# A change to a kernel

A Trainium2 kernel in raw Bass for eight cores. Each change is traced through the code before it is run; then its result is given, and at the end why.

## The inputs

From the reference program:

~~~python
D_MODEL = 2048
BATCH = 1
SEQ = 256
DEPTH = 1
GRID_W = 64
NA_HEADS = 16
NA_HEAD_DIM = 64
NA_WIDTH = NA_HEADS * NA_HEAD_DIM
NA_WIN_R = 8
NA_WIN_C = 16
GLA_HEADS = 4
GLA_DK = D_MODEL // (2 * GLA_HEADS)
GLA_DV = D_MODEL // GLA_HEADS
GLA_K = GLA_HEADS * GLA_DK
GLA_V = GLA_HEADS * GLA_DV
GLA_GATE_RANK = 16
GLA_TAU = 16.0
GLA_CHUNK = 64
PEER_HEADS = 8
PEER_NKEYS = 128
PEER_N = PEER_NKEYS * PEER_NKEYS
PEER_DKEY = 256
PEER_TOPK = 16
PEER_BLOCK = 128
PLE_DIM = 256
LN_EPS = 1e-5
DEEPNORM_ALPHA = (2.0 * DEPTH) ** 0.25
DEEPNORM_BETA = (8.0 * DEPTH) ** -0.25
IN_SPLITS = (NA_WIDTH, NA_WIDTH, NA_WIDTH, GLA_K, GLA_K, GLA_V, GLA_V, GLA_GATE_RANK, GLA_GATE_RANK, D_MODEL, D_MODEL)
IN_WIDTH = sum(IN_SPLITS)
IN_SPLIT_POINTS = tuple(int(c) for c in np.cumsum(IN_SPLITS)[:-1])
kernel_name = 'hybrid_natten_gla_peer_encoder'
_drawn_inputs = setup_inputs
def setup_inputs(seed: int = 0) -> dict:
    key = jax.random.key(seed)
    ks = jax.random.split(key, 25)
    def nrm(k, shape, scale):
        return jax.random.normal(k, shape, jnp.float32) * scale
    L, D = DEPTH, D_MODEL
    return {
        'x': nrm(ks[0], (BATCH, SEQ, D), 1.0),
        'p': nrm(ks[1], (L, BATCH, SEQ, PLE_DIM), 1.0),
        'ln_emb_g': 1.0 + nrm(ks[2], (D,), 0.02),
        'ln_emb_b': nrm(ks[3], (D,), 0.02),
        'w_in': nrm(ks[4], (L, D, IN_WIDTH), D ** -0.5),
        'b_in': nrm(ks[5], (L, IN_WIDTH), 0.01),
        'na_rpb': nrm(ks[6], (L, NA_HEADS, 2 * NA_WIN_R - 1, 2 * NA_WIN_C - 1), 0.1),
        'gla_gk_up_f': nrm(ks[7], (L, GLA_GATE_RANK, GLA_K), GLA_GATE_RANK ** -0.5),
        'gla_gk_bias_f': nrm(ks[8], (L, GLA_K), 0.01),
        'gla_gk_up_b': nrm(ks[9], (L, GLA_GATE_RANK, GLA_K), GLA_GATE_RANK ** -0.5),
        'gla_gk_bias_b': nrm(ks[10], (L, GLA_K), 0.01),
        'gla_norm_g': 1.0 + nrm(ks[11], (L, GLA_DV), 0.02),
        'w_proj_a': nrm(ks[12], (L, NA_WIDTH, D), NA_WIDTH ** -0.5),
        'w_proj_b': nrm(ks[13], (L, GLA_V, D), GLA_V ** -0.5),
        'w_out': nrm(ks[14], (L, D, D), DEEPNORM_BETA * D ** -0.5),
        'ln_a_g': 1.0 + nrm(ks[15], (L, D), 0.02),
        'ln_a_b': nrm(ks[16], (L, D), 0.02),
        'peer_wq': nrm(ks[17], (L, D, PEER_HEADS * PEER_DKEY), D ** -0.5),
        'peer_sub_keys': nrm(ks[18], (L, PEER_HEADS, 2, PEER_NKEYS, PEER_DKEY // 2), (PEER_DKEY // 2) ** -0.5),
        'peer_u': nrm(ks[19], (L, PEER_N, D), D ** -0.5),
        'peer_v': nrm(ks[20], (L, PEER_N, D), DEEPNORM_BETA),
        'w_ple': nrm(ks[21], (L, PLE_DIM, D), DEEPNORM_BETA * PLE_DIM ** -0.5),
        'w_ple_gate': nrm(ks[22], (L, D, D), D ** -0.5),
        'ln_b_g': 1.0 + nrm(ks[23], (L, D), 0.02),
        'ln_b_b': nrm(ks[24], (L, D), 0.02),
    }
def setup_inputs(seed=0):
    import zlib
    import numpy as np
    out = dict(_drawn_inputs(seed))
    spreads = {}
    factors = {'b_in': 2.969,
     'na_rpb': 2.956,
     'gla_gk_bias_f': 8.0,
     'gla_gk_bias_b': 8.0,
     'gla_norm_g': 3.68,
     'ln_b_g': 2.88,
     'ln_b_b': 2.837}
    for name, (base, spread) in spreads.items():
        noise = np.random.default_rng([zlib.crc32(name.encode()), seed]).standard_normal(out[name].shape)
        drawn = base * np.exp(spread * noise) if base else spread * noise
        out[name] = jnp.asarray(drawn.astype(out[name].dtype))
    for name, factor in factors.items():
        out[name] = (out[name] * factor).astype(out[name].dtype)
    return out
~~~

## The kernel

This version passes the check below. Parts that the changes do not touch are left out, as marked.

~~~python
from contextlib import ExitStack
import concourse.bass as bass
from concourse import mybir
CORES = 8
P = 128
D = 2048
T = 256
OWN = T // CORES
KC = D // P
FOLD = P // OWN
FW = D // FOLD
BLOCKS = T // P
NA_HEADS, NA_DIM, GRID_W, WIN_R, WIN_C = 16, 64, 64, 8, 16
NA_W = NA_HEADS * NA_DIM
GLA_HEADS, DK, DV, RANK, TAU = 4, 256, 512, 16, 16.0
GLA_K = GLA_HEADS * DK
KB = GLA_K // P
PEER_HEADS, NKEYS, TOPK = 8, 128, 16
HP = 2 * PEER_HEADS
SLOTS = PEER_HEADS * TOPK * OWN // P
PLE = 256
EPS = 1e-5
ALPHA = 2.0 ** 0.25
# ... lines 24 to 30 stand in the diff
C_GQ, C_GK = 3 * NA_W, 3 * NA_W + GLA_K
C_GV = C_GK + GLA_K
C_GG = C_GV + D
C_LR = C_GG + D
C_GA = C_LR + 2 * RANK
C_GB = C_GA + D
RING = 9
TILE = D
# ... lines 39 to 42 left out
TILES_OF = {"gq": 8, "nq": 8, "gk": 8, "nk": 8, "nv": 8, "gg": KC, "ga": KC, "gb": KC, "gv": KC, "pa": NA_W // P,
# ... lines 44 to 47 left out
def _stream():
    lights = [(m, k) for m in SPREAD for k in range(TILES_OF[m])]
    heavies = [(m, k) for m in HEAVY for k in range(TILES_OF[m])]
    order, done, share = [], 0, 0
# ... lines 52 to 56 left out
    for at, tile in ((2, ("rank", 0)), (4, ("up", 0)), (8, ("up", 1))):
        order.insert(at, tile)
    return order
STREAM = _stream()
AT = {tile: n for n, tile in enumerate(STREAM)}
DONE = {m: AT[m, n - 1] + 1 for m, n in TILES_OF.items()}
GATHERS = len(STREAM)
ROWS_RING = 6
# ... lines 65 to 72 stand in the diff
         ["pq_t", "key_scores", "b_sum", "b_var"])
SHORT_AT = {name: n for n, name in enumerate(SHORT)}
FOLDED = ["a_g", "a_b", "b_g", "b_b", "norm", "gg", "ga", "gb", "gv", "q"]
K_IDENT = 0
K_GROUP = K_IDENT + P
K_SAME = K_GROUP + P
K_TOKEN = K_SAME + P
K_MASK = K_TOKEN + OWN
# ... lines 81 to 88 stand in the diff
V_NV = V_NK + KB
V_RANK = V_NV + KB
V_COLS = V_RANK + 1
class Line:
    def __init__(self, eng, sem, nop=False):
        self.eng, self.sem, self.n, self.nop = eng, sem, 0, nop
    def step(self, ins):
        self.n += 1
        ins.then_inc(self.sem, 1)
        self.eng.wait_ge(self.sem, self.n)
        if self.nop:
            self.eng.nop(nofuse=True)
def encoder_layer(nc, x_in, consts, vectors, folded, na_bias, w_in, w_rank, decay_up,
# ... lines 102 to 104 left out
    with ExitStack() as ctx:
        def sb(name, cols, dt=F32):
            return ctx.enter_context(nc.sbuf_tensor(name, [P, cols], dt))
        def sem(name):
            return ctx.enter_context(nc.semaphore(name))
        ring = sb("weight_ring", RING * TILE)
        const = sb("constants", K_COLS)
        vec = sb("vector_table", V_COLS)
        fold = sb("folded_tables", 3 * FW)
        xn = sb("x_normed", BLOCKS * D)
        h_t = sb("h_features", KC * T)
        logs = sb("decay_logs", 2 * BLOCKS * GLA_K)
        decay = sb("decays", 2 * KB * DECAY_W)
        k_t = sb("keys_by_feature", KB * T)
        bias = sb("na_bias_table", 4 * NEAR)
        gq = sb("gla_q", DK)
        nq = sb("na_q", 256)
        gq_t = sb("gla_q_t", DK)
        nq_t = sb("na_q_t", 256)
        att = sb("gla_att", BLOCKS * P)
        att_b = sb("gla_att_back", BLOCKS * P)
        rank_t = sb("rank_t", T)
        y_t = sb("na_out_t", KB * OWN)
        row_sums = sb("att_row_sums", P)
        group_sums = sb("att_group_sums", P)
        h_own = sb("h_own", FW)
# ... lines 131 to 162 left out
        na_s = logs[:, 2 * NA_W:2 * NA_W + 4 * NEAR]
        na_pt = logs[:, 3 * NA_W:3 * NA_W + 5 * P]
        key_t = xn[:, 0:HP * NKEYS]
        rows = xn[:, D:2 * D]
# ... lines 167 to 187 left out
        def bank(n, a=0, b=FW, p0=0, p1=P):
            return ps[p0:p1, n * FW + a:n * FW + b]
# ... lines 190 to 193 left out
        iota = const[:, K_IOTA:K_IOTA + TOPK]
        iota_all = const[:, K_IOTA:K_IOTA + P]
        iota_tile = const[:, K_IOTA:K_IOTA + SLOTS]
        place = const[:, K_PLACE:K_PLACE + P]
        def mask(d):
# ... lines 199 to 207 stand in the diff
        def column(at):
            return vec[:, at:at + 1]
        def slot(pos, a=0, b=TILE, p0=0, p1=P):
            s = pos % RING * TILE
            return ring[p0:p1, s + a:s + b]
# ... lines 213 to 221 left out
        landed = [sem(f"tile_landed_{n}") for n in range(RING)]
        gathered = [sem(f"rows_gathered_{n}") for n in range(RING)]
        x_landed = [sem(f"x_landed_{n}") for n in range(2 * BLOCKS)]
        ident_landed, fold_landed, tables_landed, own_landed, keys_landed = (sem(n) for n in (
            "ident_landed", "folded_landed", "tables_landed", "own_landed", "keys_landed"))
        tile_used, hidden_done, rows_used = sem("tile_used"), sem("hidden_done"), sem("rows_used")
        consts_set = sem("consts_set")
        dve_line, act_line, top_line = sem("dve_line"), sem("act_line"), sem("top_line")
        emb_var, emb_std, emb_shift = sem("emb_var"), sem("emb_std"), sem("emb_shift")
        normed = [sem("normed_0"), sem("normed_1")]
# ... lines 232 to 237 stand in the diff
        heavy_act, heavy_dve = sem("all_tokens_taken_act"), sem("all_tokens_taken_dve")
        att_ready, sums_ready, shift_ready = sem("att_ready"), sem("row_sums_ready"), sem("att_shift_ready")
        gg_sig, a_sig, b_sig, rms_done = (sem(n) for n in ("gla_gate_sig", "sig_a_ready", "sig_b_ready", "rms_done"))
        na_max, na_exp, na_probs = sem("na_max"), sem("na_exp"), sem("na_probs")
        gains_done = sem("gains_done")
        merged, ln_square, h2_ready, out_ready = (sem(n) for n in (
            "merged", "ln_square", "h2_ready", "out_ready"))
        ple_sig, rest_ready, gates_shifted, gates_exp = (sem(n) for n in (
            "ple_sig", "residual2_ready", "gates_shifted", "gates_exp"))
        experts_ready, gelu_done, weights_ready = sem("experts_ready"), sem("gelu_done"), sem("expert_weights_ready")
        picks_coded, counted, held_ready, held_turned = (sem(n) for n in (
            "picks_coded", "experts_counted", "experts_held", "held_turned"))
        held_taken, picks_turned, picks_taken, ranked = (sem(n) for n in (
            "held_taken", "picks_turned", "picks_taken", "experts_ranked"))
        ranks_split, looked_up, lookup_taken, placed = (sem(n) for n in (
            "ranks_split", "ranks_looked_up", "lookup_taken", "picks_placed"))
        listed, once_ready, weights_placed, weights_moved = (sem(n) for n in (
            "experts_listed", "experts_once_ready", "weights_placed", "weights_moved"))
        out_stored = sem("out_stored")
        def short_bank(name):
            return 6 + SHORT_AT[name] % 2
        def wait_short(eng, name):
            eng.wait_ge(short_done, SHORT_AT[name] + 1)
        def wait_short_taken(eng, name):
            n = SHORT_AT[name]
            eng.wait_ge(short_taken[n % 2], n // 2 + 1)
# ... lines 264 to 267 left out
        def short_free(pe, name):
            n = SHORT_AT[name]
            emitted.append(name)
            assert len(emitted) == n + 1
            if n >= 2:
                pe.wait_ge(short_taken[n % 2], n // 2)
        block = ctx.enter_context(nc.Block())
        @block.sync
        def _(sp):
            def source(m, k):
                whole = {"pa": w_proj_a, "pb": w_proj_b, "wo": w_out, "wq": peer_wq, "pg": w_ple_gate, "ple": w_ple}
                if m in whole:
                    return slot(AT[m, k]), whole[m][k * P:(k + 1) * P, :]
# ... lines 281 to 288 stand in the diff
                for half in range(2):
                    a = tt * D + half * (D // 2)
                    sp.dma_start(xn[:, a:a + D // 2],
                                 x_in[2 * tt + half]).then_inc(x_landed[2 * tt + half], 16)
            for r in range(4):
                sp.dma_start(fold[32 * r:32 * r + FOLD, :], folded[r]).then_inc(fold_landed, 16)
            for pos, (m, k) in enumerate(STREAM):
                if (m, k) == ("up", 0):
                    sp.dma_start(const[:, K_SAME:K_COLS], consts[:, K_SAME:K_COLS]).then_inc(tables_landed, 16)
                if pos >= RING:
                    sp.wait_ge(tile_used, pos - RING + 1)
                dst, src = source(m, k)
                sp.dma_start(dst, src).then_inc(landed[pos % RING], 16)
            sp.wait_ge(out_ready, 1)
            sp.dma_start(out, tmp[:]).then_inc(out_stored, 16)
            sp.wait_ge(out_stored, 16)
        @block.gpsimd
        def _(pool):
# ... lines 307 to 312 stand in the diff
            for n in range(2 * SLOTS):
                g = n % SLOTS
                if n < SLOTS:
                    if n < ROWS_RING:
# ... lines 317 to 338 left out
        def _(pe):
            def mm(dst, lhs, rhs, start, stop):
                return pe.matmul(dst, lhs, rhs, start=start, stop=stop, skip_group_check=True)
# ... lines 342 to 344 left out
            def arrive(pos):
                pe.wait_ge(landed[pos % RING], 16 * (pos // RING + 1))
# ... lines 347 to 354 left out
            pe.wait_ge(feat_act, 4)
            pe.wait_ge(feat_dve, 4)
            pe.wait_ge(fold_landed, 16 * 4)
            pe.wait_ge(consts_set, 1)
# ... lines 359 to 366 stand in the diff
                    pe.wait_ge(rank_taken, 1)
                else:
# ... lines 369 to 378 stand in the diff
            def blocks_of(t):
                return lambda c: lambda k: t[:, k % 4 * P + k // 4 * OWN:k % 4 * P + (k // 4 + 1) * OWN]
            def light(m, k, lhs, table):
                pos, b = AT[m, k], LIGHT_BANK[m]
                wide = m not in ("gq", "nq")
                width = FW if wide else FW // 2
# ... lines 385 to 393 left out
                arrive(pos)
                last = k == TILES_OF[m] - 1
                for j in range(per):
                    for c in range(FOLD):
                        a = j * (D // 2) + c * width
# ... lines 399 to 404 stand in the diff
                    n = list(HEAVY).index(m)
                    if n > 0:
                        pe.wait_ge(heavy_act, n)
                        pe.wait_ge(heavy_dve, n)
# ... lines 409 to 429 stand in the diff
                short_free(pe, name)
# ... lines 431 to 448 stand in the diff
                    for kb in range(2):
                        for h in range(GLA_HEADS):
                            a = (d * KB + 2 * h + kb) * DECAY_W
                            ins = mm(bank(b, d * T, (d + 1) * T, OWN * h, OWN * (h + 1)), decay[:, a + T:a + T + OWN],
                                     decay[:, a:a + T], kb == 0, kb == 1)
                ins.then_inc(short_done, 1)
            def att_turned():
                wait_short_taken(pe, "att")
# ... lines 457 to 462 left out
                ins.then_inc(short_done, 1)
            def att_row_sums():
# ... lines 465 to 468 left out
                ins.then_inc(short_done, 1)
            def att_of_h(n):
# ... lines 471 to 477 left out
                ins.then_inc(short_done, 1)
            def own_rows():
# ... lines 480 to 485 left out
                ins.then_inc(short_done, 1)
            def short_table(job, name):
                short_free(pe, job)
                spread(bank(short_bank(job)), name).then_inc(short_done, 1)
            def na_scores(e):
# ... lines 491 to 493 left out
                wait_short_taken(pe, "nq_t")
# ... lines 495 to 501 left out
                ins.then_inc(short_done, 1)
            def na_turn(jb):
# ... lines 504 to 516 left out
                ins.then_inc(short_done, 1)
            def na_values():
# ... lines 519 to 535 left out
                ins.then_inc(short_done, 1)
# ... lines 537 to 560 left out
            def rank_experts():
                pe.wait_ge(held_ready, 1)
                mm(bank(0, P, 2 * P), held, ident_b, True, True).then_inc(held_turned, 1)
                pe.wait_ge(held_taken, 1)
                mm(bank(0, 2 * P, 3 * P), held_t, above, True, False)
                mm(bank(0, 2 * P, 3 * P), above, total, False, True).then_inc(ranked, 1)
            def look_up():
                pe.wait_ge(ranks_split, 1)
                pe.wait_ge(picks_taken, OWN // 4)
                for n in range(OWN // 4):
                    if n >= 3:
                        pe.wait_ge(lookup_taken, n - 2)
                    for t in range(4):
                        dst = bank(1 + n % 3, t * P, (t + 1) * P)
# ... lines 575 to 590 left out
            def add_groups(name, col):
                short_free(pe, name)
                mm(bank(short_bank(name), 0, 1), same, small[:, col:col + 1], True, True).then_inc(short_done, 1)
# ... lines 594 to 598 left out
            def repeat_rows(c):
# ... lines 600 to 602 left out
                mm(bank(short_bank(name)), same[r, :], h2[r, :], True, True).then_inc(short_done, 1)
            def key_scores():
# ... lines 605 to 613 left out
                ins.then_inc(short_done, 1)
            def gq_turned():
                wait_light_taken(pe, "gq")
                turn("gq_t", gq, 2)
            def nq_turned():
                wait_light_taken(pe, "nq")
                turn("nq_t", nq, 2)
            def o_turned():
                wait_light_taken(pe, "gv")
                turn("o_t", tmp, 4)
            def pq_turned():
                wait_light_taken(pe, "wq")
# ... lines 626 to 633 stand in the diff
            after[first].append(gla_att)
            after[first + 1].append(att_turned)
            after[first + 2].append(own_rows)
            after[first + 5].append(att_row_sums)
            for n in range(KC // 4):
                after[first + 6 + n].append(lambda n=n: att_of_h(n))
            after[first + 10].append(lambda: short_table("norm", "norm"))
            first = AT["nk", 7] + 3
# ... lines 642 to 644 left out
            first = AT["nv", 7] + 2
# ... lines 646 to 708 left out
        def _(act):
            line = Line(act, act_line)
            def taken(name, ins):
                ins.then_inc(short_taken[SHORT_AT[name] % 2], 1)
# ... lines 713 to 716 left out
            for tt in range(BLOCKS):
                act.wait_ge(emb_var, tt + 1)
                act.activation(ln_sd[:, 2 * tt:2 * tt + 1], ln_mv[:, 2 * tt + 1:2 * tt + 2], ACT.Sqrt,
                               bias=eps[:]).then_inc(emb_std, 1)
                if tt == 0:
                    act.wait_ge(emb_shift, 1)
                    act.activation(xn[:, 0:D], xn[:, 0:D], ACT.Identity, scale=ln_sd[:, 1:2],
                                   bias=ln_shift[:]).then_inc(normed[0], 1)
            act.wait_ge(ident_landed, 32)
            for g in range(4):
                act.wait_ge(turned, g + 1)
                for c in (4 * g, 4 * g + 1):
                    ins = act.activation(h_t[:, c * T:(c + 1) * T], bank(c // 2, c % 2 * T, (c % 2 + 1) * T), ACT.Identity,
# ... lines 730 to 737 stand in the diff
                act.activation(logs_abs[:, d * half:(d + 1) * half], ps[:, 0:half], ACT.Abs).then_inc(z_abs, 1)
            act.wait_ge(z_abs, 2)
            for d in range(2):
                v = logs_abs[:, d * half:(d + 1) * half]
                ins = act.activation(v, v, ACT.Exp, scale=-1.0)
            line.step(ins)
            for d in range(2):
                v = logs_abs[:, d * half:(d + 1) * half]
                act.activation(v, v, ACT.Ln, bias=1.0).then_inc(log_done, 1)
            def take_light(m, dst, func, scale=1.0, width=FW):
                act.wait_ge(tile_used, DONE[m])
# ... lines 749 to 764 stand in the diff
                    o = fb % 2 * T
                    ins = act.activation(dst[:, fb * step:fb * step + tokens], bank(fb // 2, o, o + tokens),
                                         ACT.Identity, bias=column(at + fb))
                ins.then_inc(heavy_act, 1)
            copy_short("nq_t", nq_t[:], 0, 256)
            take_light("gg", tmp[:], ACT.Sigmoid).then_inc(gg_sig, 1)
# ... lines 771 to 788 left out
            act.activation(small[:, 5:6], small[:, 4:5], ACT.Sqrt, bias=eps[:], scale=1.0 / DV).then_inc(rms_done, 1)
            copy_short("o_t", t_a[:])
            act.wait_ge(tile_used, DONE["nv"])
            act.activation(na_v[:, 0:FW], bank(0), ACT.Copy).then_inc(heavy_act, 1)
            copy_short("m_t", t_b[:])
            def norm_spread(x):
                name = f"{x}_var"
                wait_short_taken(act, f"{x}_sum")
                act.activation(tmp[:], cur[:], ACT.Square, bias=small[:, 1:2], accum_out=small[:, 2:3]).then_inc(ln_square, 1)
# ... lines 798 to 809 left out
            act.activation(gate[:], gate[:], ACT.Exp).then_inc(gates_exp, 1)
            for n in range(OWN // 4):
                act.wait_ge(picks_turned, n + 1)
                act.activation(row_t[:, n * FW:(n + 1) * FW], bank(1 + n % 3), ACT.Copy).then_inc(picks_taken, 1)
            act.wait_ge(held_turned, 1)
            act.activation(held_t, bank(0, P, 2 * P), ACT.Copy).then_inc(held_taken, 1)
# ... lines 816 to 822 left out
            act.activation(by_tile[:, 0:16], bank(0).rearrange("p (t g) -> p t g", g=SLOTS), ACT.Copy).then_inc(weights_ready, 1)
            act.activation(small[:, 24:25], eps[:], ACT.Sqrt)
            norm_spread("b")
        @block.vector
        def _(dve):
            line = Line(dve, dve_line)
# ... lines 829 to 834 stand in the diff
                    if q % 2 == 0:
                        dve.wait_ge(x_landed[2 * tt + q // 2], 16)
                    ins = dve.bn_stats(ln_st[:, (tt * 4 + q) * 6:(tt * 4 + q + 1) * 6],
                                       xn[:, tt * D + q * FW:tt * D + (q + 1) * FW])
                line.step(ins)
# ... lines 840 to 842 left out
                if tt == 0:
                    dve.wait_ge(emb_var, 1)
                    dve.scalar_tensor_tensor(out=ln_shift[:], in0=ln_mv[:, 0:1], scalar=-1.0, in1=ln_sd[:, 1:2],
                                             op0=ALU.mult, op1=ALU.mult).then_inc(emb_shift, 1)
                else:
                    dve.wait_ge(emb_var, 2)
                    v = xn[:, tt * D:(tt + 1) * D]
                    dve.tensor_scalar(v, v, ln_mv[:, 2 * tt:2 * tt + 1], ln_sd[:, 2 * tt + 1:2 * tt + 2],
                                      ALU.subtract, ALU.mult).then_inc(normed[1], 1)
            dve.wait_ge(ident_landed, 32)
            for g in range(4):
# ... lines 854 to 857 left out
                ins.then_inc(feat_dve, 1)
            half = BLOCKS * GLA_K
            for d in range(2):
                dve.wait_ge(tile_used, AT["up", d] + 1)
                dve.tensor_scalar(logs[:, d * half:(d + 1) * half], ps[:, 0:half], 0.0, None, ALU.min).then_inc(z_min, 1)
            dve.wait_ge(z_min, 2)
            for d in range(2):
# ... lines 865 to 876 stand in the diff
                dve.wait_ge(tile_used, DONE[m])
                for fb in range(KB // 2, KB):
                    o = fb % 2 * T
                    ins = dve.tensor_scalar(dst[:, fb * step:fb * step + tokens], bank(fb // 2, o, o + tokens),
                                            column(at + fb), None, ALU.add)
# ... lines 882 to 898 left out
            wait_short(dve, "att")
            taken("att", dve.tensor_copy(tmp[:], bank(short_bank("att"))))
            wait_short(dve, "att_t")
# ... lines 902 to 909 left out
            wait_short_taken(dve, "att_t")
            dve.tensor_tensor(att[:], att[:], att_b[:], ALU.add).then_inc(att_ready, 1)
            wait_short(dve, "h_own")
            taken("h_own", dve.tensor_copy(h_own[:], bank(short_bank("h_own"))))
            wait_short(dve, "row_sums")
            taken("row_sums", dve.tensor_copy(row_sums[:], bank(short_bank("row_sums"), 0, P)))
            wait_short_taken(dve, "row_sums")
            p = folded_table("gv")[0]
            g = slice(p, p + FOLD)
            dve.tensor_tensor(group_sums[g, :], row_sums[g, :], group[g, :], ALU.mult).then_inc(sums_ready, 1)
# ... lines 920 to 931 left out
            taken("norm", dve.tensor_tensor(silu[:], silu[:], bank(short_bank("norm")), ALU.mult))
            dve.wait_ge(decayed, 1)
            take_heavy("nk", V_NK, k_t, T, NEAR)
            dve.wait_ge(own_landed, 16 * 2)
# ... lines 936 to 942 stand in the diff
            line.step(dve.tensor_reduce(small[:, 16:20], by_head, AX.X, ALU.max))
            dve.tensor_scalar(small[:, 8:12], small[:, 16:20], -1.0, None, ALU.mult).then_inc(na_max, 1)
            dve.wait_ge(na_exp, 1)
            line.step(dve.reciprocal(small[:, 20:24], small[:, 12:16]))
            dve.tensor_tensor(by_head, by_head, small[:, 20:24].unsqueeze(2).to_broadcast([P, 4, NEAR]),
                              ALU.mult).then_inc(na_probs, 1)
# ... lines 949 to 956 left out
            dve.wait_ge(tile_used, DONE["nv"])
            dve.tensor_copy(na_v[:, FW:NA_W + FAR_V], ps[:, FW:NA_W + FAR_V]).then_inc(heavy_dve, 1)
# ... lines 959 to 961 left out
            shift = vec[:, V_NV:V_NV + KB].rearrange("p (c b) -> p b c", b=2).unsqueeze(3).to_broadcast([P, 2, FOLD, OWN])
# ... lines 963 to 973 left out
            dve.tensor_tensor(cur[:], cur[:], sig_a[:], ALU.add).then_inc(merged, 1)
            def layer_norm(x, n, gain, shift, dst, done):
# ... lines 976 to 985 left out
                dve.scalar_tensor_tensor(out=dst[:], in0=cur[:], scalar=small[:, 7:8], in1=bank(shift),
                                         op0=ALU.mult, op1=ALU.add).then_inc(done, 1)
            dve.wait_ge(tile_used, DONE["wo"])
            wait_short_taken(dve, "h_own")
# ... lines 990 to 1024 left out
            for ab in range(2):
                r = ranks_f[:, ab * 2 * TOPK:(ab + 1) * 2 * TOPK].unsqueeze(2).to_broadcast([P, 2 * TOPK, TOPK])
                top.step(dve.tensor_tensor(matched, r, iota.unsqueeze(1).to_broadcast([P, 2 * TOPK, TOPK]), ALU.is_equal))
                for hh in range(2):
                    at = (2 * hh + ab) * TOPK
# ... lines 1030 to 1033 left out
            dve.scalar_tensor_tensor(out=experts[:], in0=row_col[:, 0:2 * TOPK], scalar=float(NKEYS),
                                     in1=row_col[:, 2 * TOPK:4 * TOPK], op0=ALU.mult, op1=ALU.add).then_inc(experts_ready, 1)
# ... lines 1036 to 1055 left out
            def hold_experts():
# ... lines 1057 to 1059 left out
                dve.tensor_scalar(total, ones[:], small[:, 26:27], None, ALU.mult).then_inc(held_ready, 1)
# ... lines 1061 to 1067 left out
            def take_ranks(n):
# ... lines 1069 to 1071 left out
                for t in range(4):
                    at = 4 * n + t
# ... lines 1074 to 1084 left out
            tiles = by_token(tile_of, 2 * SLOTS)
# ... lines 1086 to 1095 left out
            def take_list():
# ... lines 1097 to 1102 left out
                dve.scalar_tensor_tensor(out=experts_v[:], in0=spare_p, scalar=0.25, in1=rank_p, op0=ALU.add,
                                         op1=ALU.add).then_inc(once_ready, 1)
            code_picks()
            wait_short_taken(dve, f"rows{FOLD - 2}")
            wait_short_taken(dve, f"rows{FOLD - 1}")
# ... lines 1108 to 1113 left out
            def expert_weights():
# ... lines 1115 to 1118 left out
                dve.tensor_tensor(by_token(tile_w, SLOTS), tiles[:, :, SLOTS:2 * SLOTS], spread_by(w_p, SLOTS),
                                  ALU.mult).then_inc(weights_placed, 1)
# ... lines 1121 to 1137 left out
            dve.wait_ge(rows_used, SLOTS)
            ins = dve.scalar_tensor_tensor(out=cur[:], in0=rest[:], scalar=1.0, in1=bank(LIGHT_BANK["y"]),
                                           op0=ALU.mult, op1=ALU.add, accum_out=small[:, 0:1])
            light_out("y", ins)
# ... lines 1142 to 1159 stand in the diff
    c[:, K_SAME:K_SAME + P] = p % OWN == q % OWN
    c[:, K_GROUP:K_GROUP + P] = p % 32 == q // OWN
    c[:, K_TOKEN:K_TOKEN + OWN] = p % OWN == np.arange(OWN)[None]
    c[:, K_IOTA:K_IOTA + P] = q
    k = np.arange(P)
# ... lines 1165 to 1199 stand in the diff
              "gg": b[C_GG:C_GG + D], "ga": b[C_GA:C_GA + D], "gb": b[C_GB:C_GB + D], "gv": b[C_GV:C_GV + D], "q": q}
    folded = np.zeros((4, FOLD, 3 * FW), b.dtype)
    for n, name in enumerate(FOLDED):
        folded[n % 4, :, n // 4 * FW:(n // 4 + 1) * FW] = tables[name].reshape(FOLD, FW)
    tiles = []
    for m, at in IN_COLS.items():
# ... lines 1206 to 1224 stand in the diff
    dr = kr[None] - qr[:, None] + WIN_R - 1
# ... lines 1226 to 1232 stand in the diff
    import numpy as np
    import concourse.bacc as bacc
    from concourse.bass_utils import run_bass_kernel_spmd
    a = {n: np.asarray(v) for n, v in inputs.items()}
    shared = {n: np.ascontiguousarray(v) for n, v in _shared(a).items()}
    maps = [{**shared, **{n: np.ascontiguousarray(v) for n, v in _of_core(a, c).items()}} for c in range(CORES)]
    nc = bacc.Bacc("TRN2", target_bir_lowering=False, num_devices=CORES)
    args = {n: nc.dram_tensor(n, v.shape, mybir.dt.from_np(v.dtype), kind="ExternalInput").ap()
            for n, v in maps[0].items()}
# ... lines 1242 to 1246 stand in the diff
~~~

## The check

Each version is built for the chip and then run in the instruction-level simulator with its race detector on. The run must end, and the outputs must be finite and agree with the reference within bounds. A version can fail by a data race, a semaphore race, a deadlock, NaN or inf, wrong values, a read of memory that it has not written, or a refusal by the build. The simulator fills memory that was never written with NaN and refuses most reads of bytes that still belong to an earlier tile.

## Change 1, to the kernel above

~~~diff
--- before.py
+++ after.py
@@ -24,7 +24,8 @@
 LOWEST = -3.0e38
 MASKED = -1.0e30
 DECAY_W = T + OWN
-NEAR = T // GRID_W * (OWN + WIN_C // 2)
+NEAR_COLS = OWN + WIN_C // 2
+NEAR = T // GRID_W * NEAR_COLS
 FAR = NEAR - P
 FAR_V = NA_W // FOLD
 C_NQ, C_NK, C_NV = 0, NA_W, 2 * NA_W
@@ -65,8 +66,7 @@
 LIGHT = SPREAD + LATE + ("y",)
 LIGHT_AT = {m: n for n, m in enumerate(LIGHT)}
 LIGHT_BANK = {m: 4 + n % 2 for n, m in enumerate(LIGHT)}
-SHORT = ([f"decay{n}" for n in range(2 * KB)] +
-         ["gq_t", "nq_t", "att", "att_t", "h_own", "row_sums"] +
+SHORT = (["gq_t", "nq_t", "att", "att_t", "h_own", "row_sums"] +
          [f"att_h{n}" for n in range(KC // 4)] +
          ["norm", "na_s0", "na_s1", "na_p0", "na_p1", "o_t", "na_out", "na_out_t", "m_t", "a_sum", "a_var", "h2_t"] +
          [f"rows{n}" for n in range(FOLD)] +
@@ -81,8 +81,7 @@
 K_IOTA = K_MASK + 2 * BLOCKS * OWN
 K_PLACE = K_IOTA + P
 K_PART = K_PLACE + P
-K_SUMS = K_PART + 1
-K_COLS = K_SUMS + BLOCKS * 2 * DECAY_W
+K_COLS = K_PART + 1
 V_GAIN, V_SHIFT = 0, KC
 V_GK = 2 * KC
 V_NK = V_GK + KB
@@ -199,9 +198,15 @@
             a = K_MASK + d * BLOCKS * OWN
             m = const[:, a:a + BLOCKS * OWN].rearrange("p (j i) -> p j i", j=BLOCKS)
             return m.unsqueeze(2).to_broadcast([P, BLOCKS, GLA_HEADS, OWN])
-        def decay_sums(tb, d):
-            a = K_SUMS + (tb * 2 + d) * DECAY_W
-            return const[:, a:a + DECAY_W]
+        def near_of(k):
+            return logs[:, k * P:(k + 1) * P]
+        def far_of(k):
+            a = 2688 + k * FAR if k < 12 else 3712 + (k - 12) * FAR
+            return logs[:, a:a + FAR]
+        def decay_by_block(d):
+            return decay[:, d * KB * DECAY_W:(d + 1) * KB * DECAY_W].rearrange("p (f c) -> p f c", c=DECAY_W)
+        def scanned_by_block(d):
+            return logs[:, d * KB * T:(d + 1) * KB * T].rearrange("p (f t) -> p f t", t=T)
         def folded_table(name, a=0, b=FW):
             n = FOLDED.index(name)
             return 32 * (n % 4), n // 4 * FW + a, n // 4 * FW + b
@@ -232,6 +237,8 @@
         turned, feat_act, feat_dve = sem("x_turned"), sem("features_act"), sem("features_dve")
         rank_taken, z_min, z_abs = (sem(n) for n in ("rank_taken", "z_min", "z_abs"))
         log_done, logs_ready, decayed = sem("log_done"), sem("logs_ready"), sem("decayed")
+        logs_scanned, exponents_ready, decay_taken = sem("logs_scanned"), sem("exponents_ready"), sem("decay_taken")
+        same_run_set, near_ready = sem("same_run_set"), sem("near_ready")
         short_done = sem("short_done")
         short_taken = [sem("short_taken_6"), sem("short_taken_7")]
         light_taken = [sem("light_taken_4"), sem("light_taken_5")]
@@ -281,8 +288,8 @@
                 if m in IN_AT:
                     return slot(AT[m, k]), w_in[IN_AT[m] + k]
                 if m == "rank":
-                    return slot(AT[m, k], 0, KC * 64), w_rank
-                return slot(AT[m, k], 0, GLA_K, 32 * k, 32 * (k + 1)), decay_up[k]
+                    return slot(AT[m, k], 0, KC * 2 * RANK), w_rank
+                return slot(AT[m, k], 0, GLA_K, 32 * k, 32 * k + RANK + 1), decay_up[k]
             sp.dma_start(const[:, 0:K_SAME], consts[:, 0:K_SAME]).then_inc(ident_landed, 16)
             sp.dma_start(vec[:], vectors).then_inc(ident_landed, 16)
             for tt in range(BLOCKS):
@@ -307,6 +314,13 @@
             pool.wait_ge(tile_used, AT["gk", 0])
             pool.dma_start(bias[:], na_bias).then_inc(own_landed, 16)
             pool.dma_start(p_own[:], p_t).then_inc(own_landed, 16)
+            pool.wait_ge(decay_taken, 5)
+            pool.wait_ge(feat_act, 4)
+            pool.wait_ge(feat_dve, 4)
+            for k in range(KC):
+                h = h_t[:, k * T:(k + 1) * T].rearrange("p (r c) -> p r c", c=GRID_W)
+                pool.tensor_copy(near_of(k).rearrange("p (r c) -> p r c", c=OWN), h[:, :, 0:OWN]).then_inc(near_ready, 1)
+                pool.tensor_copy(far_of(k).rearrange("p (r c) -> p r c", c=NEAR_COLS - OWN), h[:, :, OWN:NEAR_COLS]).then_inc(near_ready, 1)
             wait_short(pool, f"att_h{KC // 4 - 1}")
             pool.dma_start(key_t, keys).then_inc(keys_landed, 16)
             pool.wait_ge(experts_ready, 1)
@@ -359,8 +373,10 @@
             def low_rank():
                 arrive(AT["rank", 0])
                 for k in range(KC):
-                    ins = mm(bank(0, 0, T, 0, 64), slot(AT["rank", 0], k * 64, (k + 1) * 64), h_t[:, k * T:(k + 1) * T],
-                             k == 0, k == KC - 1)
+                    for d in range(2):
+                        a = (2 * k + d) * RANK
+                        ins = mm(bank(0, 0, T, 32 * d, 32 * d + RANK), slot(AT["rank", 0], a, a + RANK),
+                                 h_t[:, k * T:(k + 1) * T], k == 0, k == KC - 1)
                 ins.then_inc(tile_used, 1)
             def expand(d):
                 if d == 0:
@@ -369,10 +385,10 @@
                     pe.wait_ge(z_abs, 1)
                 arrive(AT["up", d])
                 r = slice(32 * d, 32 * d + RANK + 1)
-                for tb in range(BLOCKS):
-                    for n in range(2):
-                        ins = mm(bank(2 * tb + n), rank_t[r, tb * P:(tb + 1) * P],
-                                 slot(AT["up", d], n * FW, (n + 1) * FW, r.start, r.stop), True, True)
+                for fb in range(KB):
+                    o = fb % 2 * T
+                    ins = mm(bank(fb // 2, o, o + T), slot(AT["up", d], fb * P, (fb + 1) * P, r.start, r.stop), rank_t[r, :],
+                             True, True)
                 ins.then_inc(tile_used, 1)
             def own_columns(c):
                 return lambda k: h_t[:, k * T:k * T + OWN]
@@ -399,6 +415,10 @@
                         ins = mm(bank(b, 0, width, OWN * c, OWN * (c + 1)), lhs(c)(per * k + j), slot(pos, a, a + width),
                                  table is None and k == 0, last and j == per - 1)
                 ins.then_inc(tile_used, 1)
+            def by_row(kk):
+                return h_t[:, kk * T:(kk + 1) * T].rearrange("p (r c) -> p r c", c=GRID_W)
+            def by_near(t):
+                return t.rearrange("p (r c) -> p r c", c=NEAR_COLS)
             def heavy(m, k):
                 pos, tokens = AT[m, k], HEAVY[m]
                 if k == 0:
@@ -409,21 +429,26 @@
                     else:
                         pe.wait_ge(z_abs, 2)
                 arrive(pos)
+                if m == "nv" and k == 0:
+                    pe.wait_ge(near_ready, 2 * KC)
                 for j in range(2):
                     kk, last = 2 * k + j, k == 7 and j == 1
                     if m == "nv":
                         for n in range(2):
                             a = j * (D // 2) + n * FW
-                            mm(bank(n), h_t[:, kk * T:kk * T + P], slot(pos, a, a + FW), kk == 0, last)
+                            mm(bank(n), near_of(kk), slot(pos, a, a + FW), kk == 0, last)
                         for q in range(FOLD):
                             a = j * (D // 2) + q * FAR_V
-                            ins = mm(bank(2, 0, FAR_V, FAR * q, FAR * (q + 1)), h_t[:, kk * T + P:kk * T + NEAR],
+                            ins = mm(bank(2, 0, FAR_V, FAR * q, FAR * (q + 1)), far_of(kk),
                                      slot(pos, a, a + FAR_V), kk == 0, last)
                         continue
                     for fb in range(KB):
                         a, o = j * (D // 2) + fb * P, fb % 2 * T
-                        ins = mm(bank(fb // 2, o, o + tokens), slot(pos, a, a + P), h_t[:, kk * T:kk * T + tokens],
-                                 kk == 0 and fb % 2 == 0, last)
+                        if m == "nk":
+                            dst, src = by_near(bank(fb // 2, o, o + tokens)), by_row(kk)[:, :, 0:NEAR_COLS]
+                        else:
+                            dst, src = bank(fb // 2, o, o + tokens), h_t[:, kk * T:kk * T + tokens]
+                        ins = mm(dst, slot(pos, a, a + P), src, kk == 0 and fb % 2 == 0, last)
                 ins.then_inc(tile_used, 1)
             def turn(name, src, blocks, dst=None):
                 b = short_bank(name)
@@ -431,18 +456,9 @@
                 for n in range(blocks):
                     ins = pe.transpose(bank(b, n * P, (n + 1) * P), src[:, n * P:(n + 1) * P], ident)
                 ins.then_inc(short_done, 1)
-            def decay_exponents(n):
-                d, fb = n // KB, n % KB
-                name = f"decay{n}"
-                pe.wait_ge(logs_ready, 2)
-                pe.wait_ge(tables_landed, 16)
-                short_free(pe, name)
-                for tb in range(BLOCKS):
-                    a = (d * BLOCKS + tb) * GLA_K + fb * P
-                    ins = mm(bank(short_bank(name), 0, DECAY_W), logs[:, a:a + P], decay_sums(tb, d), tb == 0, tb == BLOCKS - 1)
-                ins.then_inc(short_done, 1)
             def gla_att():
                 pe.wait_ge(decayed, 1)
+                pe.wait_ge(tables_landed, 16)
                 b = short_bank("att")
                 short_free(pe, "att")
                 for d in range(2):
@@ -626,8 +642,6 @@
                 turn("pq_t", tmp, 4)
             after = {n: [] for n in range(len(STREAM))}
             first = AT["up", 1] + 6
-            for n in range(2 * KB):
-                after[first + n].append(lambda n=n: decay_exponents(n))
             after[first + 2 * KB].append(gq_turned)
             after[first + 2 * KB + 1].append(nq_turned)
             first = AT["gk", 7] + 8
@@ -730,8 +744,10 @@
                                          scale=column(V_GAIN + c), bias=column(V_SHIFT + c))
                 ins.then_inc(feat_act, 1)
             act.wait_ge(tile_used, AT["rank", 0] + 1)
-            act.activation(rank_t[0:64, :], bank(0, 0, T, 0, 64), ACT.Identity,
-                           bias=vec[0:64, V_RANK:V_RANK + 1]).then_inc(rank_taken, 1)
+            for d in range(2):
+                r = slice(32 * d, 32 * d + RANK)
+                ins = act.activation(rank_t[r, :], bank(0, 0, T, r.start, r.stop), ACT.Identity, bias=vec[r, V_RANK:V_RANK + 1])
+            ins.then_inc(rank_taken, 1)
             half = BLOCKS * GLA_K
             for d in range(2):
                 act.wait_ge(z_min, d + 1)
@@ -749,16 +765,21 @@
                 return act.activation(dst, bank(LIGHT_BANK[m], 0, width), func, scale=scale)
             def light_out(m, ins):
                 ins.then_inc(light_taken[LIGHT_AT[m] % 2], 1)
-            act.wait_ge(logs_ready, 2)
-            for n in range(2 * KB):
-                name = f"decay{n}"
-                wait_short(act, name)
-                taken(name, act.activation(decay[:, n * DECAY_W:(n + 1) * DECAY_W], bank(short_bank(name), 0, DECAY_W),
-                                           ACT.Exp, scale=1.0 / TAU))
-                if n == 2:
-                    light_out("gq", take_light("gq", gq[:], ACT.Copy, width=256))
-                if n == 10:
-                    light_out("nq", take_light("nq", nq[:], ACT.Copy, scale=NA_DIM ** -0.5, width=256))
+            light_out("gq", take_light("gq", gq[:], ACT.Copy, width=256))
+            from_own, to_end = (decay_by_block(d) for d in range(2))
+            sum_own, sum_end = (scanned_by_block(d) for d in range(2))
+            act.wait_ge(logs_scanned, 1)
+            act.activation(from_own[:, :, 0:OWN], sum_own[:, :, 0:OWN], ACT.Exp, scale=-1.0 / TAU)
+            act.activation(from_own[:, :, T:DECAY_W], sum_own[:, :, 0:OWN], ACT.Exp, scale=1.0 / TAU).then_inc(decay_taken, 1)
+            act.wait_ge(exponents_ready, 1)
+            act.activation(from_own[:, :, OWN:T], from_own[:, :, OWN:T], ACT.Exp, scale=1.0 / TAU).then_inc(decay_taken, 1)
+            act.wait_ge(logs_scanned, 2)
+            act.activation(to_end[:, :, OWN + 1:T], sum_end[:, :, OWN:T - 1], ACT.Exp, scale=1.0 / TAU).then_inc(decay_taken, 1)
+            act.wait_ge(exponents_ready, 2)
+            act.activation(to_end[:, :, T:DECAY_W], to_end[:, :, 0:OWN], ACT.Exp, scale=-1.0 / TAU).then_inc(decay_taken, 1)
+            act.wait_ge(decay_taken, 4)
+            act.activation(to_end[:, :, 0:OWN], to_end[:, :, 0:OWN], ACT.Exp, scale=1.0 / TAU).then_inc(decay_taken, 1)
+            light_out("nq", take_light("nq", nq[:], ACT.Copy, scale=NA_DIM ** -0.5, width=256))
             def take_heavy(m, at, dst, step, tokens):
                 act.wait_ge(tile_used, DONE[m])
                 for fb in range(KB // 2):
@@ -829,6 +850,11 @@
             def taken(name, ins):
                 ins.then_inc(short_taken[SHORT_AT[name] % 2], 1)
             dve.memset(ones[:], 1.0)
+            dve.memset(rank_t[:], 1.0)
+            runs = k_t[:].rearrange("p (f t) -> p f t", t=T)
+            line.step(dve.memset(k_t[:], 1.0))
+            dve.memset(runs[:, :, 0:1], 0.0)
+            dve.memset(runs[:, :, OWN:OWN + 1], 0.0).then_inc(same_run_set, 1)
             dve.memset(eps[:], EPS).then_inc(consts_set, 1)
             for tt in range(BLOCKS):
                 for q in range(4):
@@ -865,12 +891,27 @@
                 dve.wait_ge(log_done, d + 1)
                 v = logs[:, d * half:(d + 1) * half]
                 dve.tensor_tensor(v, v, logs_abs[:, d * half:(d + 1) * half], ALU.subtract).then_inc(logs_ready, 1)
+            dve.wait_ge(same_run_set, 1)
+            for d in range(2):
+                dve.wait_ge(logs_ready, d + 1)
+                v = logs[:, d * half:(d + 1) * half]
+                dve.tensor_tensor_scan(v, k_t[:], v, 0.0, ALU.mult, ALU.add).then_inc(logs_scanned, 1)
+            from_own, to_end = (decay_by_block(d) for d in range(2))
+            sum_own, sum_end = (scanned_by_block(d) for d in range(2))
+            dve.wait_ge(logs_scanned, 1)
+            dve.tensor_tensor(from_own[:, :, OWN:T], sum_own[:, :, T - 1:T].to_broadcast([P, KB, T - OWN]), sum_own[:, :, OWN:T],
+                              ALU.subtract).then_inc(exponents_ready, 1)
+            dve.wait_ge(logs_scanned, 2)
+            dve.tensor_scalar(to_end[:, :, 0:1], sum_end[:, :, OWN - 1:OWN], -1.0, None, ALU.mult)
+            dve.tensor_tensor(to_end[:, :, 1:OWN], sum_end[:, :, 0:OWN - 1], sum_end[:, :, OWN - 1:OWN].to_broadcast([P, KB, OWN - 1]),
+                              ALU.subtract).then_inc(exponents_ready, 1)
+            dve.memset(to_end[:, :, OWN:OWN + 1], 1.0)
             wait_short(dve, "gq_t")
             ins = dve.tensor_copy(gq_t[:], bank(short_bank("gq_t"), 0, 256))
             taken("gq_t", ins)
             wait_short_taken(dve, "gq_t")
-            wait_short_taken(dve, f"decay{2 * KB - 2}")
-            wait_short_taken(dve, f"decay{2 * KB - 1}")
+            dve.wait_ge(decay_taken, 5)
+            dve.wait_ge(tables_landed, 16)
             def light_out(m, ins):
                 ins.then_inc(light_taken[LIGHT_AT[m] % 2], 1)
             def take_heavy(m, at, dst, step, tokens):
@@ -936,7 +977,12 @@
             for e in range(2):
                 name, s = f"na_s{e}", slice(2 * e * NEAR, 2 * (e + 1) * NEAR)
                 wait_short(dve, name)
-                taken(name, dve.tensor_tensor(na_s[:, s], bank(short_bank(name), 0, 2 * NEAR), bias[:, s], ALU.add))
+                scores_of = bank(short_bank(name), 0, 2 * NEAR).rearrange("p (g r c) -> p g r c", g=2, c=NEAR_COLS)
+                for a, b, u, z in ((0, P, 0, OWN), (P, NEAR, OWN, NEAR_COLS)):
+                    dst, shift = (t[:, s].rearrange("p (g j) -> p g j", g=2)[:, :, a:b].rearrange("p g (r c) -> p g r c", c=z - u)
+                                  for t in (na_s, bias))
+                    ins = dve.tensor_tensor(dst, scores_of[:, :, :, u:z], shift, ALU.add)
+                taken(name, ins)
             wait_short_taken(dve, "na_s0")
             wait_short_taken(dve, "na_s1")
             by_head = na_s.rearrange("p (g j) -> p g j", g=4)
@@ -1142,18 +1188,17 @@
             layer_norm("b", 2, 2, 3, tmp, out_ready)
 def _own_tokens(core):
     import numpy as np
-    own = np.arange(core * OWN, (core + 1) * OWN)
+    first = core * OWN
+    down = first % GRID_W >= GRID_W // 2
+    order = (first + OWN - 1 - np.arange(T) if down else first + np.arange(T)) % T
+    own, near = order[:OWN], order.reshape(T // GRID_W, GRID_W)[:, :NEAR_COLS]
+    near = np.concatenate([near[:, :OWN].ravel(), near[:, OWN:].ravel()])
     start = np.clip(own % GRID_W - WIN_C // 2, 0, GRID_W - WIN_C)
-    col = np.arange(T) % GRID_W
-    near = (col >= start.min()) & (col < start.min() + NEAR * GRID_W // T)
-    assert near[own].all() and start.max() + WIN_C <= start.min() + NEAR * GRID_W // T
-    far = ~near
-    near[own] = False
-    return own, np.concatenate([own, np.flatnonzero(near), np.flatnonzero(far)])
+    assert start.min() >= near.min() % GRID_W and start.max() + WIN_C - 1 <= near.max() % GRID_W
+    return own, order, near, down
 def _constants(core):
     import numpy as np
-    own, order = _own_tokens(core)
-    first, last = own[0], own[-1]
+    own, order, _, down = _own_tokens(core)
     c = np.zeros((P, K_COLS), np.float32)
     p, q = np.arange(P)[:, None], np.arange(P)[None]
     c[:, K_IDENT:K_IDENT + P] = p == q
@@ -1165,35 +1210,13 @@
     c[:, K_PLACE + 8 * (k % 16) + (k // 16 + k % 16 // 2) % 8] = k
     c[:, K_PART] = k
     seen = np.stack([order[:, None] <= own[None], order[:, None] > own[None]])
+    seen = seen[::-1] if down else seen
     c[:, K_MASK:K_MASK + 2 * BLOCKS * OWN] = (
         seen.reshape(2, BLOCKS, P, OWN).transpose(2, 0, 1, 3).reshape(P, -1))
-    t, j = order[:, None], order[None]
-    sums = np.zeros((2, T, DECAY_W), np.float32)
-    sums[0, :, :T] = ((j < t) & (t < first)).astype(np.float32) - ((first <= t) & (t <= j) & (j <= last))
-    sums[1, :, :T] = ((last < t) & (t < j)).astype(np.float32) - ((j <= t) & (t <= last) & (j >= first))
-    i = own[None]
-    sums[0, :, T:] = (first <= t) & (t <= i)
-    sums[1, :, T:] = (i <= t) & (t <= last)
-    c[:, K_SUMS:] = sums.reshape(2, BLOCKS, P, DECAY_W).transpose(2, 1, 0, 3).reshape(P, -1)
     return c
 def _shared(a):
     import numpy as np
     w, b = a["w_in"][0], a["b_in"][0]
-    w_rank = np.zeros((D, 64), w.dtype)
-    up = np.zeros((2, 32, GLA_K), w.dtype)
-    vectors = np.zeros((P, V_COLS), b.dtype)
-    for d, x in enumerate(("f", "b")):
-        at = C_LR + d * RANK
-        w_rank[:, 32 * d:32 * d + RANK] = w[:, at:at + RANK]
-        vectors[32 * d:32 * d + RANK, V_RANK] = b[at:at + RANK]
-        vectors[32 * d + RANK, V_RANK] = 1.0
-        up[d, :RANK] = a["gla_gk_up_" + x][0]
-        up[d, RANK] = a["gla_gk_bias_" + x][0]
-    vectors[:, V_GAIN:V_GAIN + KC] = a["ln_emb_g"].reshape(KC, P).T
-    vectors[:, V_SHIFT:V_SHIFT + KC] = a["ln_emb_b"].reshape(KC, P).T
-    vectors[:, V_GK:V_GK + KB] = b[C_GK:C_GK + GLA_K].reshape(KB, P).T
-    vectors[:, V_NK:V_NK + KB] = b[C_NK:C_NK + NA_W].reshape(KB, P).T
-    vectors[:, V_NV:V_NV + KB] = b[C_NV:C_NV + NA_W].reshape(KB, P).T
     q = np.concatenate([b[C_GQ:C_GQ + GLA_K].reshape(FOLD, -1), b[C_NQ:C_NQ + NA_W].reshape(FOLD, -1)], axis=1)
     tables = {"a_g": a["ln_a_g"], "a_b": a["ln_a_b"],
               "b_g": a["ln_b_g"], "b_b": a["ln_b_b"], "norm": np.tile(a["gla_norm_g"].reshape(-1), FOLD),
@@ -1206,19 +1229,17 @@
         rows = D // TILES_OF[m] // P
         cols = D // rows
         tiles.append(w[:, at:at + cols].reshape(TILES_OF[m], rows, P, cols).transpose(0, 2, 1, 3).reshape(-1, P, D))
-    return {"vectors": vectors, "folded": folded, "w_in": np.concatenate(tiles),
-            "w_rank": w_rank.reshape(KC, P, 64).transpose(1, 0, 2).reshape(P, KC * 64), "decay_up": up,
+    return {"folded": folded, "w_in": np.concatenate(tiles),
             "w_proj_a": a["w_proj_a"][0], "w_proj_b": a["w_proj_b"][0], "w_out": a["w_out"][0], "w_ple": a["w_ple"][0],
             "peer_wq": a["peer_wq"][0], "w_ple_gate": a["w_ple_gate"][0],
             "keys": a["peer_sub_keys"][0].reshape(HP, NKEYS, P).transpose(2, 0, 1).reshape(P, HP * NKEYS),
             "peer_u": a["peer_u"][0], "peer_v": a["peer_v"][0]}
 def _of_core(a, core):
     import numpy as np
-    own, order = _own_tokens(core)
+    own, order, near, down = _own_tokens(core)
     x = a["x"][0]
     n_rows = T // GRID_W
     assert n_rows <= WIN_R
-    near = order[:NEAR]
     qr, qc, kr, kc = own // GRID_W, own % GRID_W, near // GRID_W, near % GRID_W
     start = np.clip(qc - WIN_C // 2, 0, GRID_W - WIN_C)
     seen = (kc[None] >= start[:, None]) & (kc[None] < start[:, None] + WIN_C)
@@ -1226,7 +1247,24 @@
     dc = np.where(seen, kc[None] - qc[:, None] + WIN_C - 1, 0)
     table = np.where(seen[None], a["na_rpb"][0][:, dr, dc], np.float32(MASKED)).astype(x.dtype)
     table = table.reshape(FOLD, 2, 2, OWN, NEAR).transpose(0, 3, 2, 1, 4).reshape(P, 4 * NEAR)
-    return {"x_in": x[order].reshape(BLOCKS, P, 2, D // 2).transpose(0, 2, 1, 3).reshape(2 * BLOCKS, P, D // 2),
+    w, b = a["w_in"][0], a["b_in"][0]
+    w_rank = np.zeros((D, 2 * RANK), w.dtype)
+    up = np.zeros((2, RANK + 1, GLA_K), w.dtype)
+    vectors = np.zeros((P, V_COLS), b.dtype)
+    for d, name in enumerate(("b", "f") if down else ("f", "b")):
+        at = C_LR + (name == "b") * RANK
+        w_rank[:, RANK * d:RANK * (d + 1)] = w[:, at:at + RANK]
+        vectors[32 * d:32 * d + RANK, V_RANK] = b[at:at + RANK]
+        up[d, :RANK] = a["gla_gk_up_" + name][0]
+        up[d, RANK] = a["gla_gk_bias_" + name][0]
+    vectors[:, V_GAIN:V_GAIN + KC] = a["ln_emb_g"].reshape(KC, P).T
+    vectors[:, V_SHIFT:V_SHIFT + KC] = a["ln_emb_b"].reshape(KC, P).T
+    vectors[:, V_GK:V_GK + KB] = b[C_GK:C_GK + GLA_K].reshape(KB, P).T
+    vectors[:, V_NK:V_NK + KB] = b[C_NK:C_NK + NA_W].reshape(KB, P).T
+    vectors[:, V_NV:V_NV + KB] = b[C_NV:C_NV + NA_W].reshape(KB, P).T
+    return {"vectors": vectors, "decay_up": up,
+            "w_rank": w_rank.reshape(KC, P, 2 * RANK).transpose(1, 0, 2).reshape(P, KC * 2 * RANK),
+            "x_in": x[order].reshape(BLOCKS, P, 2, D // 2).transpose(0, 2, 1, 3).reshape(2 * BLOCKS, P, D // 2),
             "consts": _constants(core), "na_bias": table,
             "p_t": a["p"][0, 0][own].T.reshape(PLE // P, P, OWN).transpose(1, 0, 2).reshape(P, PLE // P * OWN)}
 def kernel(**inputs):
@@ -1242,5 +1280,7 @@
     out = nc.dram_tensor("out", (P, FW), mybir.dt.float32, kind="ExternalOutput").ap()
     encoder_layer(nc, out=out, **args)
     r = run_bass_kernel_spmd(nc, maps, core_ids=list(range(CORES)))
-    rows = [np.asarray(r.results[c]["out"]).reshape(FOLD, OWN, FW).transpose(1, 0, 2).reshape(OWN, D) for c in range(CORES)]
-    return np.concatenate(rows).reshape(1, T, D)
+    y = np.zeros((T, D), np.float32)
+    for c in range(CORES):
+        y[_own_tokens(c)[0]] = np.asarray(r.results[c]["out"]).reshape(FOLD, OWN, FW).transpose(1, 0, 2).reshape(OWN, D)
+    return y.reshape(1, T, D)
~~~

### Trace

1. The diff, hunk by hunk.
 - `NEAR_COLS` is 40, so `NEAR` stays 4*40 = 160, `FAR` 32.
 - Sixteen `decay{n}` names leave `SHORT`; `K_SUMS` leaves the constants.
 - `near_of`, `far_of` alias `logs`; `decay_by_block` and `scanned_by_block` are views. Five semaphores are new.
 - SP: rank tile 512 columns, `up` tiles 17 rows. Pool: 32 copies of `h_t` into `logs`.
 - PE: rank outputs at partitions 0:16 and 32:48, `expand` feature-major, `nv` reads the copies, `nk` takes 40 columns per row, the decay matmuls go.
 - ACT: two rank copies, six Exp passes. DVE: memsets, two scans, exponents, new score addition.
 - Host: token order, masks, direction swap, output scatter.

2. Rank. The PE accumulates `bank(0, 0, T, 32 * d, 32 * d + RANK)` with start at k=0 for each d. Does the second start wipe the first? The Trainium skill's PSUM page says a first matmul clears bits only in the quadrants it writes; d=0 is in quadrant 0, d=1 in quadrant 1. The slot offset (2k+d)*16 runs from 0 to 496, and the host layout is 32 columns per k with d at 16d. They agree.

3. `expand` reads `rank_t` rows 0:17 and 32:49, but ACT writes only 0:16 and 32:48. Who writes rows 16 and 48? `dve.memset(rank_t[:], 1.0)`, ahead of the memset of `eps` that increments `consts_set`. The PE waits on `consts_set` before `low_rank`, and ACT waits on the rank tile. Both orders hold. The slot rows read, 17, equal the rows loaded.

4. `expand` outputs: fb=0 at bank 0 columns 0:256, fb=1 at 256:512, fb=7 at bank 3 256:512. Each has start true. A start in one half clears bits and not data, and nothing accumulates further. `ps[:, 0:2048]` is therefore fb-major with 256 tokens, as `scanned_by_block` assumes. Bank reuse still passes through `z_min` and `z_abs`.

5. Scan. `k_t` is set to 1 and stepped; then columns 0 and 32 of every block become 0, and the last memset increments `same_run_set`. State = mask*state + log, so positions 0:32 and 32:256 each get their own prefix sum. Could `gk` overwrite the mask early? ACT's `take_heavy` follows its `logs_scanned` wait for 2, and DVE has its own wait for 2. The in-place scan waits for `logs_ready` d+1. Closed.

6. Direction 0. Own keys get exp(-S/16), queries exp(S/16). Keys at 32:256 get total minus prefix: the sum over later positions, which ends next to the own block because the order wraps. Position 255 gives exp(0). Masked positions get a non-positive exponent, hence a finite value.

7. Direction 1. Position 0 holds -total, position i holds prefix(i-1)-total, i.e. minus the sum i..31. ACT writes the query column with scale -1/16, then waits for `decay_taken` 4 before overwriting its source with scale +1/16. Counts: 1 after the query part of `from_own`, 2 after its far part, 3 after `to_end[33:256]`, 4 and 5 as above. Column 32 is memset to 1.0 and no ACT pass covers it. All 288 columns of both directions are written.

8. Does DVE use column 32 before its memset lands? The `gq_t` copy follows on the same queue, and DVE waits for that copy's `short_taken`. VectorE is strict FIFO per the skill's PSUM page, and the wait stands before the later decay products. The lines holding the products are left out, but `decay_taken` 5 and `tables_landed` are waited for ahead of them.

9. Do DVE and ACT meet in `decay`? ACT writes columns 0:32 and 256:288 while DVE writes 32:256; in `to_end`, ACT writes 33:256 while DVE writes 0:33. The elements are disjoint. In-place Exp passes wait for `exponents_ready` 1 and 2.

10. Reversed cores. For first=32 the order starts 63, 62, ..., 32. Columns reach down to 24, and the lowest window start is 24; unreversed columns reach 39 against a need of 38. Swapping "b" and "f" and `seen[::-1]` pairs local direction 0 with the backward gate and mask. Key j'<i' decays over j'+1..i', which is tokens i..j-1, the backward rule formerly in `sums[1]`. Direction 1 on the diagonal gives 1, as forward needs. The output is scattered by the same `own`.

11. Pool copies. `near_of(15)` ends at 2048, `far_of` spans 2688:3072 and 3712:3840; `na_s` is 2048:2688 and `na_pt` 3072:3712, so nothing overlaps. Are scan results still being read? `decay_taken` 5 follows every ACT reader, and through `exponents_ready` 2 both DVE readers. The definition of `na_v` is left out; its printed writers wait for `DONE["nv"]`. Pool works SBUF to SBUF, legal for it, and the PE waits for 2*KC = 32, the exact number of increments.

12. Token orders. `nk` and so `k_t` are row-major in 40s. The score addition reads `[g, r, 0:32]` into 0:128 and `[g, r, 32:40]` into 128:160, the order of `near` in the bias and of the `nv` rows. First trip [P,2,4,32], second [P,2,4,8]; one input is in PSUM, one in SBUF, three free dimensions each. That matches and is legal.

13. Removed waits. The decay matmuls held `tables_landed`; `gla_att` and DVE now hold it, before the mask and the tables from `K_SAME` on. `K_GROUP` lies past `K_SAME`? In the code `K_GROUP = K_IDENT + P` and `K_SAME = K_GROUP + P`, so the group table lands with the identity. ACT shows no direct read of the later tables.

14. Short banks. Sixteen names leave, so parity stays: `gq_t` is 0 on bank 6, `nq_t` is 1 on bank 7, `att` is 2 and waits for `short_taken[0]` 1. Could ACT's early `gq` wait deadlock? The printed PE work up to it needs from ACT only signals already given, and `nv` needs Pool, which needs ACT passes fed by DVE scans. The PE needs `decayed` only in `gla_att`, set later. The exact stream order is left out; no printed cycle appears.

15. Nothing traced fails. The riskiest access is Pool overwriting `logs`, closed by `pool.wait_ge(decay_taken, 5)` before and `pe.wait_ge(near_ready, 2 * KC)` after. What remains is an unprinted alias of `logs` or the builder's view of the scan. The forecast is a pass.

Verdict before the run: it passes the check (chance of passing: 80 in 100).

### Result

The version passed the check. It also gave the right result on a Trainium2 chip.

## Why change 1 passed

A near version failed with a data race:

~~~text
RaceCondition: Single-core race (core 0)
READ(decay_logs) without proper synchronization with prior op WRITE(decay_logs) which is Pool instruction #7, but this READ is only synchronized with Pool instructions through #4.
Prior Instruction I-427 :  PL TensorCopy wait:S[features_dve]>=4 out=[dt.float32@decay_logs_set:[[4096, 128], [1, 128]]] in=[dt.float32@h_features_set:[[4096, 128], [64, 4], [1, 32]]] 
[cut]
~~~

From that version to this one:

~~~diff
--- before.py
+++ after.py
@@ -320,7 +320,6 @@
             for k in range(KC):
                 h = h_t[:, k * T:(k + 1) * T].rearrange("p (r c) -> p r c", c=GRID_W)
-                pool.tensor_copy(near_of(k).rearrange("p (r c) -> p r c", c=OWN), h[:, :, 0:OWN])
-                ins = pool.tensor_copy(far_of(k).rearrange("p (r c) -> p r c", c=NEAR_COLS - OWN), h[:, :, OWN:NEAR_COLS])
-            ins.then_inc(near_ready, 1)
+                pool.tensor_copy(near_of(k).rearrange("p (r c) -> p r c", c=OWN), h[:, :, 0:OWN]).then_inc(near_ready, 1)
+                pool.tensor_copy(far_of(k).rearrange("p (r c) -> p r c", c=NEAR_COLS - OWN), h[:, :, OWN:NEAR_COLS]).then_inc(near_ready, 1)
             wait_short(pool, f"att_h{KC // 4 - 1}")
             pool.dma_start(key_t, keys).then_inc(keys_landed, 16)
@@ -431,4 +430,6 @@
                         pe.wait_ge(z_abs, 2)
                 arrive(pos)
+                if m == "nv" and k == 0:
+                    pe.wait_ge(near_ready, 2 * KC)
                 for j in range(2):
                     kk, last = 2 * k + j, k == 7 and j == 1
~~~

The place where it could most easily have broken is Pool's new use of `decay_logs`: 32 copies write the packed `h_t` columns there, and TensorE's `nv` matmuls read them through `near_of(kk)` and `far_of(kk)`. Each copy carries `.then_inc(near_ready, 1)`, 16 trips of two, and the PE runs `pe.wait_ge(near_ready, 2 * KC)`, which is 32, before its first `nv` read. `pool.wait_ge(decay_taken, 5)` keeps the copies behind the reads of the scanned logs.

The near version put one increment on the last copy, and `heavy` had no `near_ready` wait. Its message names I-427, a Pool TensorCopy whose 128-wide output and 4 by 32 input match the `near_of` copy, as Pool instruction #7. The read was ordered only through #4. The reader is not named. The only wait added stands before the first `nv` matmul, whose `near_of(kk)` operands are what these copies write, and the version with that wait passed.

The rule on cross-engine dependencies comes from the Trainium skill: engines synchronize only through semaphores. Its GPSIMD page adds that consecutive Pool instructions are no barrier between Q7 cores. No run with the wait but a single increment is shown, so the runs do not tell whether the wait alone would have sufficed.

The trace in hindsight. The forecast was right. Step 11 decided it: it matched 32 increments to the PE wait and put the copies after `decay_taken` 5. It counted the increments without saying whether each copy needs its own.

Step 11, false: "both DVE readers". Three DVE instructions read the scanned logs: two subtractions and the `tensor_scalar` into `to_end[:, :, 0:1]`, which has no increment.

Step 6, false: "Masked positions get a non-positive exponent". Own-block keys masked as later than the query use scale `-1.0 / TAU` on non-positive sums, so their exponent is non-negative.

Steps 8, 11 and 14 rested partly on left-out lines: the decay products, `na_v` and the stream order. The pass settles those doubts for the runs made, including the host reordering.

To carry over. When a change moves a matmul operand into a buffer filled by several Pool copies, check that every copy is covered by a semaphore increment and that the PE, before each read, has waited for a count that covers the copies it reads. Check too that the copies wait for the buffer's earlier readers.
